# A change to a kernel

A Trainium2 kernel in raw Bass. Each change is traced through the code before it is run; then its result is given, and at the end why.

## The inputs

From the reference program:

~~~python
D_MODEL = 1024
BATCH = 1
SEQ = 256
DEPTH = 2
N_META = 16
CHUNK = 128
PAD = CHUNK - N_META
EPS = 1e-6
NEG_INF = -1e30
D_FF = 2816
FOX_HEADS = 8
FOX_DIM = 64
FOX_W = FOX_HEADS * FOX_DIM
GDN_HEADS = 4
GDN_DK = 128
GDN_DV = 128
GDN_CONV = 4
GDN_QKW = GDN_HEADS * GDN_DK
GDN_VW = GDN_HEADS * GDN_DV
GDN_QKV = 2 * GDN_QKW + GDN_VW
HYB_SIZES = (FOX_W, FOX_W, FOX_W, FOX_HEADS, GDN_QKV, GDN_HEADS, GDN_HEADS, GDN_VW)
HYB_IN = 3 * FOX_W + FOX_HEADS + GDN_QKV + 2 * GDN_HEADS + GDN_VW
MIX_W = FOX_W + GDN_VW
RWKV_HEAD = 64
RWKV_HEADS = D_MODEL // RWKV_HEAD
RWKV_DECAY_LORA = 64
RWKV_A_LORA = 64
RWKV_GATE_LORA = 160
RWKV_GN_EPS = 64e-5
_first_inputs = first_inputs
_narrow_inputs = first_inputs
ATTN_HEADS = 8
HEAD_DIM = 64
ATTN_W = ATTN_HEADS * 2 * HEAD_DIM
Q_BLOCK = 128
LRU_W = D_MODEL
LRU_BLOCKS = 8
LRU_BW = LRU_W // LRU_BLOCKS
LRU_C = 8.0
CONV_W = 4
N_BRANCH = 2
IN_COLS = 3 * ATTN_W + 2 * LRU_W + N_BRANCH * D_MODEL
PEER_HEADS = 8
N_KEYS = 128
def setup_inputs(seed=0):
    out = dict(first_inputs(seed))
    for name, value in second_inputs(seed + 1).items():
        if name != "x":
            out[name + "_2"] = value
    return out
def setup_inputs(seed=0):
    import zlib
    import numpy as np
    out = dict(_drawn_inputs(seed))
    spreads = {}
    factors = {'lambda_qk_2': 3.553,
     'subln_g_2': 29.877,
     'conv_b_2': 6.587,
     'gate_a_b_2': 23.674,
     'gate_x_b_2': 22.879}
    for name, (base, spread) in spreads.items():
        noise = np.random.default_rng([zlib.crc32(name.encode()), seed]).standard_normal(out[name].shape)
        drawn = base * np.exp(spread * noise) if base else spread * noise
        out[name] = __import__('jax').numpy.asarray(drawn.astype(out[name].dtype))
    for name, factor in factors.items():
        out[name] = (out[name] * factor).astype(out[name].dtype)
    return out
~~~

## The kernel

This version passes the check below. Parts that the changes do not touch are left out, as marked.

~~~python
import itertools
import math
from collections import namedtuple
from contextlib import ExitStack, contextmanager
import numpy as np
import concourse.bass as bass
from concourse import mybir
F32 = mybir.dt.float32
U32 = mybir.dt.uint32
ALU = mybir.AluOpType
ACT = mybir.ActivationFunctionType
AX = mybir.AxisListType.X
P = 128
D = 1024
KD = D // P
SEQ = 256
META = 16
T = SEQ + META
FF = 2816
KF = FF // P
EPS = 1e-6
# ... lines 22 to 24 left out
RWKV_H, RWKV_N = 16, 64
RWKV_PAIRS = RWKV_H // 2
GN_EPS = 64e-5
C = 64
NC = -(-T // C)
TP = NC * C
LEVELS = 6
TOK_TILES = [(0, P), (P, P), (2 * P, T - 2 * P)]
NEG = -1e30
REGION = 5632
SLOT = REGION // 2
def named(**items):
    return namedtuple("Named", items)(**items)
# ... lines 38 to 43 left out
VEC, NV = columns([
# ... lines 45 to 55 left out
NKEPT = CONST["ones64"][0]
def constant(cst, name, rows=slice(None), first=0, n=None):
    kept, early = cst
# ... lines 59 to 86 left out
    for name, first, heads, wide, value in (("sel", ROW_F, FOX_H, P, -8.0), ("sel_g64", ROW_A, GDN_H, C, 1.0),
                                            ("sel", ROW_A, GDN_H, P, 1.0), ("sel", ROW_B, GDN_H, P, 1.0),
                                            ("spread_one", 0, KD, P, 1.0), ("spread_two", 0, 2 * KD, P // 2, 1.0)):
# ... lines 90 to 112 left out
        sems = {n: ctx.enter_context(nc.semaphore(n)) for n in ("act_step", "dve_step", "pool_step") + names}
# ... lines 114 to 121 left out
class Weights:
    def __init__(self, nc, ctx):
        self.ring = ctx.enter_context(nc.sbuf_tensor("weight_ring", [P, 2 * REGION], F32))
        self.landed = [[ctx.enter_context(nc.semaphore(f"weights_landed_{r}{s}")) for s in range(2)] for r in range(2)]
    def slot(self, region, s, wide):
        at = region * REGION + s * SLOT
        return self.ring[:, at:at + wide]
    def first(self, eng, region, tile, wide):
# ... lines 130 to 136 left out
def vec(ctx_vec, name, first=0, n=None):
    at, wide = VEC[name]
    return ctx_vec[:, at + first:at + first + (wide if n is None else n)]
def square_tile(act, S, x, norm, m, done, cols):
    if m >= 2:
        act.wait_ge(S.summed, m - 1)
    to = norm.sums if m == 0 else norm.squares[:, m % 2, :]
# ... lines 144 to 152 left out
def norm_act(act, S, rs, bank):
    act.wait_ge(S.square_sum, 1)
    act.activation(rs, bank, ACT.Sqrt, bias=EPS, scale=1.0 / D).then_inc(S.root, 1)
# ... lines 156 to 158 left out
def head_sums(pe, cst, src, tiles, heads_per_tile, out, done):
    rows = KD * heads_per_tile
    for m in range(tiles):
        pick = constant(cst, ("pick_one", "pick_two")[heads_per_tile - 1], first=rows - heads_per_tile * (m + 1), n=rows)
        mm = pe.matmul(out[0:rows, :], pick, src[:, m, :], start=(m == 0), stop=(m == tiles - 1))
    mm.then_inc(done, 1)
def spread_head(pe, cst, rows, m, heads_per_tile, out):
    n = KD * heads_per_tile
    spread = constant(cst, ("spread_one", "spread_two")[heads_per_tile - 1], slice(0, n), m * P, P)
    return pe.matmul(out, spread, rows[0:n, :], start=True, stop=True)
NORM = ("square_sum", "root")
NEXT_NORM = ("squares", "summed", "scaled")
def gemm_pe(pe, w, region, count, halves, rhs, banks, ready, free, ktiles=KD, hidden=None):
    with pe.Fori(0, count // 2) as i:
        for s in range(2):
            pe.wait_ge(w.landed[region][s], 16 * (i + 1))
            wt = w.slot(region, s, halves * ktiles * P).rearrange("p (h k m) -> p h k m", h=halves, k=ktiles)
            for h in range(halves):
                pe.wait_ge(free, (2 * i + s) * halves + h + 1)
                for k in range(ktiles):
                    if hidden is not None and s == h == 0:
                        pe.wait_ge(hidden, k + 3)
                    mm = pe.matmul(banks[s * halves + h], wt[:, h, k, :], rhs[:, k, :],
                                   start=(k == 0), stop=(k == ktiles - 1))
                mm.then_inc(ready, 1)
def first_block(nc, a, w, x, xn, norm, late_const, cst, vcs, psum, psum_all):
    def const(name, rows=slice(None), first=0, n=None):
        return constant(cst, name, rows, first, n)
    ones, ident, ones64 = const("ones"), const("ident"), const("ones64")
    def pair_tiles(name, *lead):
        return lambda i: a[name][(*lead, i)]
    W2 = 2 * KD * P
    plan = [
        (pair_tiles("ffn_in", 0), W2), (pair_tiles("ffn_out", 0), FF),
# ... lines 193 to 199 stand in the diff
        w.rest(sp, g % 2, *plan[g], count, tile_ready, per)
        if cleared is not None:
            for sem in w.landed[cleared]:
                sp.sem_clear(sem)
# ... lines 204 to 210 stand in the diff
            rs = norm.rs[:, cols]
            with phase(nc, *NORM, *NEXT_NORM, "tile_ready", "bank_free", "gate_ready", "hidden_ready", "out_ready", "out_free", "consts",
                       shared=w.landed[(g + 1) % 2]) as (block, S):
                @block.sync
                def _(sp):
                    load_rest(sp, g, KF, S.tile_ready, 2, cleared=None)
                    load_rest(sp, g + 1, KD, S.out_ready, 1, cleared=g % 2)
                    if g == 0:
                        sp.wait_ge(late_const, 16 * 2)
                @block.tensor
                def _(pe):
                    norm_pe(pe, S, ones, norm, banks[7], cols)
                    gemm_pe(pe, w, g % 2, KF, 2, xn[:, :, cols], banks[0:4], S.tile_ready, S.bank_free)
# ... lines 224 to 229 stand in the diff
                            act.wait_ge(S.bank_free, 4 + 4 * i + 2 * s + 1)
                            act.activation(gate[:, s, :], gate[:, s, :], ACT.Silu).then_inc(S.gate_ready, 1)
                    squares_act(act, S, S.out_free, 2, cols)
                @block.vector
                def _(dve):
                    step = Steps(dve, S.dve_step)
                    dve.sem_inc(S.bank_free, 4)
                    dve.sem_inc(S.out_free, 2)
                    dve.sem_inc(S.hidden_ready, 2)
                    norm_dve(dve, S, step, rs)
                    with dve.Fori(0, KF // 2) as i:
                        for s in range(2):
                            up = hid[:, 2 * i + s, :]
                            dve.wait_ge(S.tile_ready, 4 * i + 2 * s + 1)
                            dve.wait_ge(S.hidden_ready, 2 * i + s + 1)
                            dve.tensor_tensor(gate[:, s, :], banks[2 * s], rs, ALU.mult).then_inc(S.bank_free, 1)
                            dve.wait_ge(S.tile_ready, 4 * i + 2 * s + 2)
                            dve.tensor_tensor(up, banks[2 * s + 1], rs, ALU.mult).then_inc(S.bank_free, 1)
                            dve.wait_ge(S.bank_free, 4 + 4 * i + 2 * s + 2)
                            dve.wait_ge(S.gate_ready, 2 * i + s + 1)
                            dve.tensor_tensor(up, up, gate[:, s, :], ALU.mult).then_inc(S.hidden_ready, 1)
                    add_back(dve, S, 0.5, banks[4:6], S.out_ready, S.out_free, cols, gain)
    def add_back(dve, S, scale, banks, ready, free, cols, gain):
        n = len(banks)
        for m in range(KD):
            dve.wait_ge(ready, m + 1)
            dve.scalar_tensor_tensor(out=x[:, m, cols], in0=banks[m % n], scalar=scale, in1=x[:, m, cols],
                                     op0=ALU.mult, op1=ALU.add).then_inc(free, 1)
            if gain is not None:
                dve.wait_ge(free, n + m + 1)
                dve.tensor_scalar(xn[:, m, cols], x[:, m, cols], gain[:, m:m + 1], None, ALU.mult).then_inc(S.scaled, 1)
# ... lines 261 to 276 left out
    def solve_pe(pe, S, c, groups, b, banks_of):
        def products(s, out, left, right, done):
            first = stream_columns(groups, s).start
# ... lines 280 to 302 left out
    def solve_dve(dve, S, step, c, groups, b, banks_of, beside=None):
# ... lines 304 to 335 left out
        sb = lambda k, shape: cx.enter_context(nc.sbuf_tensor(f"{name}_{k}", shape, F32))
        return named(NT=sb("NT", [P, n])[:, :], NL=sb("NL", [P, LEVELS, n]) if NL is None else NL[:, 0:LEVELS * n].rearrange("p (l n) -> p l n", l=LEVELS), X=sb("X", [P, n]), XT=sb("XT", [P, n]), Y=Y[:, 0:n])
    def hybrid(g):
        banks = [b[:, 0:T] for b in psum]
        NZ = 24
        PADC = CONV - 1
        with ExitStack() as cx:
# ... lines 343 to 345 left out
            rows = sb("rows", [P, TP])
            mixed = sb("mixed", [P, KD, T])
            cum = sb("cum", [64, TP])
# ... lines 349 to 353 left out
            with ExitStack() as c1:
                conv = c1.enter_context(nc.sbuf_tensor("conv_out", [P, 12, T], F32))
                wv = c1.enter_context(nc.sbuf_tensor("wv", [P, KD, 512], F32))
# ... lines 357 to 360 left out
                with phase(nc, *NORM, "tile_ready", "bank_free", "side_weights", "v_ready", "v_read", "rows_ready", "conv_ready", "silu_ready", "held",
                           "token_sums", "token_root", shared=w.landed[g % 2]) as (block, S):
                    @block.sync
                    def _(sp):
                        load_rest(sp, g, NZ // 2, S.tile_ready, 2)
# ... lines 366 to 705 left out
            with ExitStack() as c6:
# ... lines 707 to 713 left out
                with phase(nc, "forgets", "forgets_in", "biased", "fox_scores", "added", "shifted", "exps", "probs", "turned", "turned_in", "fox_out", "fox_read") as (block, S):
# ... lines 715 to 756 left out
                    def _(dve):
# ... lines 758 to 763 left out
                        def bias(n):
# ... lines 765 to 794 left out
                    def _(act):
                        def exps(u):
# ... lines 797 to 801 left out
                            last.then_inc(S.exps, 1)
                        for h in range(FOX_H):
                            act.wait_ge(S.forgets, h + 1)
                            act.activation(plain[:, h, :], psum[4 + h % 4][:, 0:T], ACT.Copy).then_inc(S.forgets_in, 1)
# ... lines 806 to 818 left out
            with phase(nc, *NEXT_NORM, "tile_ready", "bank_free", shared=w.landed[(g + 1) % 2]) as (block, S):
                @block.sync
                def _(sp):
                    load_rest(sp, g + 1, KD // 2, S.tile_ready, 2)
                @block.tensor
                def _(pe):
                    gemm_pe(pe, w, (g + 1) % 2, KD // 2, 2, mixed, banks[0:4], S.tile_ready, S.bank_free)
                @block.scalar
                def _(act):
                    squares_act(act, S, S.bank_free, 4, whole)
                @block.vector
# ... lines 830 to 1029 stand in the diff
                    G = RWKV_PAIRS
                    arc = sb("arc", [P, G, 2 * C], c4)
                    dup = {n: sb(f"{n}_dup", [P, G, 2, C], c4) for n in "bkv"}
                    tok = {n: sb(f"{n}_tok", [P, G, C], c4) for n in "bkv"}
                    rb, ak, rk = (sb(n, [P, G * C], c4) for n in ("arb_t", "aak_t", "ark_t"))
                    rhs, U, state, scaled = (sb(n, [P, G, C], c4) for n in ("rw_rhs", "rw_u", "rw_state", "rw_scaled"))
                    fac = sb("rw_fac", [P, 2, KD], c4)
# ... lines 1037 to 1041 left out
                    with phase(nc, *SOLVE, "dve_held", "chunk_in", "scores", "scores_read", "turned", "turned_in", "rhs_product", "rhs_ready", "u_product",
# ... lines 1043 to 1090 left out
                        def _(act):
                            with act.Fori(0, NC) as c:
                                for n, name in enumerate("bkv"):
                                    act.wait_ge(S.turned, 3 * c + n + 1)
                                    src = two(4 + 2 * (n % 2))
# ... lines 1096 to 1143 left out
                with phase(nc, "sums", "centred", "y_squares", "variances", "y_root", "y_inverse", "y_spread") as (block, S):
# ... lines 1145 to 1154 left out
                    def _(act):
                        act.wait_ge(S.centred, 1)
                        act.activation(sq[:, :, :], yt[:, :, tail], ACT.Square).then_inc(S.y_squares, 1)
                        act.wait_ge(S.variances, 1)
                        act.activation(inverse, tail_banks[7][0:RWKV_H, :], ACT.Sqrt, bias=GN_EPS, scale=1.0 / RWKV_N).then_inc(S.y_root, 1)
                    @block.vector
                    def _(dve):
                        step = Steps(dve, S.dve_step)
                        dve.wait_ge(S.sums, KD)
# ... lines 1164 to 1167 left out
                        dve.reciprocal(inverse, inverse).then_inc(S.y_inverse, 1)
# ... lines 1169 to 1178 left out
                with phase(nc, *NEXT_NORM, "tile_ready", "bank_free", shared=w.landed[(g + 3) % 2]) as (block, S):
                    @block.sync
                    def _(sp):
                        load_rest(sp, g + 3, KD // 2, S.tile_ready, 2)
                    @block.tensor
                    def _(pe):
                        gemm_pe(pe, w, (g + 3) % 2, KD // 2, 2, yt[:, :, tail], tail_banks[0:4], S.tile_ready, S.bank_free)
                    @block.scalar
                    def _(act):
                        squares_act(act, S, S.bank_free, 4, tail)
                    @block.vector
                    def _(dve):
                        dve.sem_inc(S.bank_free, 4)
                        add_back(dve, S, 1.0, tail_banks[0:4], S.tile_ready, S.bank_free, tail, vec(vcs, "ffn_norm", 3 * KD, KD))
# ... lines 1193 to 1200 stand in the diff
        @block.scalar
        def _(act):
            norm_act(act, S, rs, psum[7][:, 0:T - META])
        @block.tensor
        def _(pe):
            norm_pe(pe, S, ones, norm, psum[7][:, 0:T - META], tail)
        @block.vector
        def _(dve):
            step = Steps(dve, S.dve_step)
            gain = vec(vcs, "final_norm")
# ... lines 1211 to 1222 left out
PH, NKEYS, TOPK = 8, 128, 16
# ... lines 1224 to 1231 left out
def constants2():
# ... lines 1233 to 1236 left out
    bias = np.where(rel[:, None, :] >= 0, -8.0 * slopes[None, :, None] * rel[:, None, :], 8 * NEG)
# ... lines 1238 to 1243 left out
def second_block(nc, a, w, h, spare, cst, psum, psum_all):
    with ExitStack() as ctx:
        vcs = ctx.enter_context(nc.sbuf_tensor("vec2_sb", [P, NV2], F32))
# ... lines 1247 to 1251 left out
        banks = [b[:, 0:T2] for b in psum]
        W2 = 2 * KD * P
        def const(name):
            return constant(cst, name)
        def vec2(name, first=0, n=None):
# ... lines 1257 to 1294 left out
        with nc.Fori(0, DEPTH) as l:
            tile = {n: (lambda i, n=n: a[n][l, i]) for n in ("w_in2", "br_attn", "br_lru", "w_out2", "peer_q")}
            with ExitStack() as mixer:
# ... lines 1298 to 1306 left out
                with nc.sbuf_tensor("wv2", [P, KD, D], F32) as wv:
                    with phase(nc, "tile_ready", "bank_free", "vectors", "v_weights", "v_ready", "soft_exp", "soft_log", "lam_sums", "lam_exp",
                               "constants", shared=w.landed[0]) as (block, S):
                        @block.sync
                        def _(sp):
                            sp.dma_start(vcs[:, :], a["vec2"][l]).then_inc(S.vectors, 16)
                            w.first(sp, 0, tile["w_in2"], W2)
                            w.rest(sp, 0, tile["w_in2"], W2, NQK // 2, S.tile_ready, 2)
                            w.first(sp, 1, late_tile, W2)
# ... lines 1316 to 1387 left out
                        def _(sp):
                            w.rest(sp, 1, late_tile, W2, (NZ - NQK) // 2, S.late_ready, 1)
                            w.first(sp, 0, tile["br_attn"], W2)
# ... lines 1391 to 1508 left out
                        def _(sp):
                            sp.dma_start(wg[:, :, :, :], a["lru_w"][l]).then_inc(S.gate_weights, 16)
                            w.rest(sp, 0, tile["br_attn"], W2, KD // 2, S.branch_ready, 2)
                            w.first(sp, 1, tile["br_lru"], W2)
# ... lines 1513 to 1585 left out
                    with phase(nc, "tile_ready", "bank_free", shared=w.landed[region]) as (block, S):
                        @block.sync
                        def _(sp):
                            w.rest(sp, region, tile[name], W2, KD // 2, S.tile_ready, 2)
                            w.first(sp, 1 - region, tile[nxt], W2)
                        @block.tensor
                        def _(pe):
                            gemm_pe(pe, w, region, KD // 2, 2, src, banks[0:4], S.tile_ready, S.bank_free)
# ... lines 1594 to 1642 left out
                    def _(sp):
                        sp.dma_start(keys[:, :, :], a["sub_keys"][l]).then_inc(S.keys_in, 16)
                        w.rest(sp, 1, tile["peer_q"], W2, PH, S.query_ready, 1)
                        sp.wait_ge(S.keys_in, 16)
# ... lines 1647 to 1873 left out
def tiles_of(wt, halves=1):
# ... lines 1875 to 1885 left out
    rows = np.zeros((D, 96), hyb.dtype)
    rows[:, ROW_F:ROW_F + 8], rows[:, ROW_A:ROW_A + 4], rows[:, ROW_B:ROW_B + 4] = ff, ga, gb
    bias, alog = np.zeros((P, 1), hyb.dtype), np.zeros((P, 1), hyb.dtype)
# ... lines 1889 to 1909 left out
        "rwkv_r": tiles_of(f("rwkv_w_r")[0], 2), "rwkv_k": tiles_of(f("rwkv_w_k")[0], 2),
        "rwkv_v": tiles_of(f("rwkv_w_v")[0], 2), "rwkv_o": tiles_of(f("rwkv_w_o")[0], 2),
# ... lines 1912 to 1946 left out
        xn = ctx.enter_context(nc.sbuf_tensor("xn", [P, KD, T], F32))
        kept = ctx.enter_context(nc.sbuf_tensor("cst", [P, NKEPT], F32))
# ... lines 1949 to 1954 left out
            vcs = sb("vcs", [P, NV])[:, :]
# ... lines 1956 to 1970 left out
                def _(act):
                    act.dma_start(vcs, a["vec"]).then_inc(S.vec_in, 16)
                    act.wait_ge(S.x_in, 16 * 2)
                    for m in range(KD):
                        square_tile(act, S, x, norm, m, S.squares, whole)
                    act.wait_ge(S.vec_in, 16)
# ... lines 1977 to 1991 left out
            def _(sp):
                sp.dma_start(out, h).then_inc(S.stored, 16)
                sp.wait_ge(S.stored, 16)
# ... lines 1995 to 2009 left out
~~~

## The check

Each version is built for the chip and then run in the instruction-level simulator with its race detector on. The run must end, and the outputs must be finite and agree with the reference within bounds. A version can fail by a data race, a semaphore race, a deadlock, NaN or inf, wrong values, a read of memory that it has not written, or a refusal by the build. The simulator fills memory that was never written with NaN and refuses most reads of bytes that still belong to an earlier tile.

## Change 1, to the kernel above

~~~diff
--- before.py
+++ after.py
@@ -193,7 +193,7 @@
         (pair_tiles("hyb_in"), W2), (pair_tiles("hyb_out"), W2),
         (pair_tiles("ffn_in", 1), W2), (pair_tiles("ffn_out", 1), FF),
         (pair_tiles("ffn_in", 2), W2), (pair_tiles("ffn_out", 2), FF),
-        (pair_tiles("rwkv_r"), W2), (pair_tiles("rwkv_k"), W2), (pair_tiles("rwkv_v"), W2), (pair_tiles("rwkv_o"), W2),
+        (pair_tiles("rwkv_k"), W2), (pair_tiles("rwkv_v"), W2), (pair_tiles("rwkv_r"), W2), (pair_tiles("rwkv_o"), W2),
         (pair_tiles("ffn_in", 3), W2), (pair_tiles("ffn_out", 3), FF),
     ]
     def load_rest(sp, g, count, tile_ready, per, cleared=None):
@@ -204,7 +204,7 @@
         if g + 1 < len(plan):
             w.first(sp, (g + 1) % 2, *plan[g + 1])
     whole, tail = slice(0, T), slice(META, T)
-    def ffn(g, n, cols, gain):
+    def ffn(g, n, cols, gain, side_loads=()):
         wide = cols.stop - cols.start
         with nc.sbuf_tensor(f"hidden_{n}", [P, KF, wide], F32) as hid, nc.sbuf_tensor(f"gate_{n}", [P, 2, wide], F32) as gate:
             banks = [b[:, 0:wide] for b in psum]
@@ -224,6 +224,8 @@
                     gemm_pe(pe, w, (g + 1) % 2, KD, 1, hid, banks[4:6], S.out_ready, S.out_free, KF, hidden=S.hidden_ready)
                 @block.scalar
                 def _(act):
+                    for to, name in side_loads:
+                        act.dma_start(to, a[name]).then_inc(lora_in, 16)
                     norm_act(act, S, rs, banks[7])
                     with act.Fori(0, KF // 2) as i:
                         for s in range(2):
@@ -830,200 +832,234 @@
                 def _(dve):
                     dve.sem_inc(S.bank_free, 4)
                     add_back(dve, S, 1.0, banks[0:4], S.tile_ready, S.bank_free, whole, vec(vcs, "ffn_norm", KD, KD))
-    def rwkv(g):
+    rwkv_keep = named(**{n: [P, KD, T] for n in ("gate", "bonus")}, **{n: [P, KD, TP] for n in ("r", "k", "v", "a", "kk")},
+                      decay_end=[P, KD, NC], decay_mid=[P, KD, NC])
+    def lora_weights(kept):
+        flat = lambda t: t[:, :, :].rearrange("p m t -> p (m t)")
+        k, v, gate = flat(kept.k), flat(kept.v), flat(kept.gate)
+        rows = lambda t, n: t.rearrange("p (k m) -> p k m", m=n)
+        return named(w1=rows(v[:, 0:512], 64), g2=v[:, 512:1536], g2b=v[0:32, 1536:2560], a1=rows(k[:, 0:512], 64),
+                     w2a2=rows(k[0:64, 512:2560], D), g1=rows(gate[:, 0:KD * 160], 160))
+    def rwkv(g, kept, lora):
         banks = [b[:, 0:T] for b in psum]
         MU_R, MU_W, MU_K, MU_V, MU_A, MU_G = range(6)
+        FALL = math.exp(-0.5)
         with ExitStack() as cx:
             sb = lambda n, shape, where=cx: where.enter_context(nc.sbuf_tensor(n, shape, F32))
-            gate = sb("rw_gate", [P, KD, T])
-            bonus = sb("bonus", [P, KD, T])
-            r, k, v, a_, kk = (sb(n, [P, KD, TP]) for n in ("rw_r", "rw_k", "rw_v", "rw_a", "rw_kk"))
-            decay_end = sb("decay_end", [P, KD, NC])
-            decay_mid = sb("decay_mid", [P, KD, NC])
+            gate, bonus, r, k, v, a_, kk, decay_end, decay_mid = kept
             with ExitStack() as c0:
                 cum = sb("rw_cum", [P, KD, TP], c0)
                 xx = sb("xx", [P, KD, T], c0)
-                mix = [sb("mix_a", [P, KD, T], c0), sb("mix_b", [P, KD, T], c0)]
-                def mix_dve(dve, which, dst):
-                    mu = vec(vcs, "mu", which * KD, KD)
-                    for m in range(KD):
-                        last = dve.scalar_tensor_tensor(out=dst[:, m, :], in0=xx[:, m, :], scalar=mu[:, m:m + 1], in1=xn[:, m, :],
-                                                        op0=ALU.mult, op1=ALU.add)
-                    return last
-                with phase(nc, *NORM) as (block, S):
-                    @block.scalar
-                    def _(act):
-                        norm_act(act, S, norm.rs[:, :], banks[7])
+                mix_a, mix_b = sb("mix_a", [P, KD, T], c0), sb("mix_b", [P, KD, T], c0)
+                hw = bonus[0:64, 0:2, :]
+                temp = norm.squares
+                hg = temp[:, 0, :], temp[0:32, 1, :]
+                ring = norm.sums[:, :], norm.rs[:, :]
+                DECAY_OUT, RATE_OUT, GATE_IN, GATE_OUT, KK_SUM, RK_SUM, SIDE = 2, 10, 18, 20, 28, 36, 36
+                side_bank = lambda n: banks[4 + n % 4]
+                with phase(nc, *NORM, "mixed_w", "mixed_a", "mixed_k", "mixed_g", "mixed_v", "mixed_r", "side", "side_read", "k_ready", "k_free",
+                           "v_ready", "v_free", "r_ready", "r_free", "cum_ready", "exps", "grown_read", "kk_raw", "kk_squares", "kk_root", "kk_done",
+                           "rk_ready", "rk_sums", "rk_read", shared=(*w.landed[g % 2], lora_in)) as (block, S):
+                    @block.sync
+                    def _(sp):
+                        load_rest(sp, g, KD // 2, S.k_ready, 2)
+                        load_rest(sp, g + 1, KD // 2, S.v_ready, 2, cleared=g % 2)
+                        load_rest(sp, g + 2, KD // 2, S.r_ready, 2, cleared=(g + 1) % 2)
                     @block.tensor
                     def _(pe):
+                        def side_free(n):
+                            if n >= 4:
+                                pe.wait_ge(S.side_read, n - 3)
+                        def project(which, m, src, mixed, ready):
+                            region = (g + which) % 2
+                            if m % 2 == 0:
+                                pe.wait_ge(w.landed[region][m // 2 % 2], 16 * (m // 4 + 1))
+                            wt = w.slot(region, m // 2 % 2, W2).rearrange("p (h k m) -> p h k m", h=2, k=KD)
+                            for q in range(KD):
+                                if m == 0:
+                                    pe.wait_ge(mixed, q + 1)
+                                mm = pe.matmul(banks[m % 4], wt[:, m % 2, q, :], src[:, q, :], start=(q == 0), stop=(q == KD - 1))
+                            mm.then_inc(ready, 1)
+                        def sum_bonus(m):
+                            if m >= 4:
+                                pe.wait_ge(S.rk_read, m - 3)
+                            else:
+                                side_free(RK_SUM + m)
+                            pe.wait_ge(S.rk_ready, m + 1)
+                            pe.matmul(side_bank(RK_SUM + m), ones64, bonus[:, m, :], start=True, stop=True).then_inc(S.rk_sums, 1)
                         norm_pe(pe, S, ones, norm, banks[7], whole)
+                        pe.wait_ge(lora_in, 16 * len(lora))
+                        for n, (wt, src, mixed) in enumerate(((lora.w1, mix_a, S.mixed_w), (lora.a1, mix_b, S.mixed_a))):
+                            for q in range(KD):
+                                pe.wait_ge(mixed, q + 1)
+                                mm = pe.matmul(side_bank(n)[0:64, :], wt[:, q, :], src[:, q, :], start=(q == 0), stop=(q == KD - 1))
+                            mm.then_inc(S.side, 1)
+                        for which, first in enumerate((DECAY_OUT, RATE_OUT)):
+                            for m in range(KD):
+                                if m == 0:
+                                    pe.wait_ge(S.side_read, which + 1)
+                                side_free(first + m)
+                                pe.matmul(side_bank(first + m), lora.w2a2[:, which, m * P:(m + 1) * P], hw[:, which, :], start=True, stop=True).then_inc(S.side, 1)
+                        for m in range(KD):
+                            if m >= 4:
+                                pe.wait_ge(S.k_free, m - 3)
+                            project(0, m, mix_a, S.mixed_k, S.k_ready)
+                        for n, (m0, mn) in enumerate(((0, P), (P, 32))):
+                            side_free(GATE_IN + n)
+                            for q in range(KD):
+                                pe.wait_ge(S.mixed_g, q + 1)
+                                mm = pe.matmul(side_bank(GATE_IN + n)[0:mn, :], lora.g1[:, q, m0:m0 + mn], mix_b[:, q, :], start=(q == 0), stop=(q == KD - 1))
+                            mm.then_inc(S.side, 1)
+                        pe.wait_ge(S.side_read, GATE_OUT)
+                        for m in range(KD):
+                            side_free(GATE_OUT + m)
+                            pe.matmul(side_bank(GATE_OUT + m), lora.g2[:, m * P:(m + 1) * P], hg[0], start=True, stop=False)
+                            pe.matmul(side_bank(GATE_OUT + m), lora.g2b[:, m * P:(m + 1) * P], hg[1], start=False, stop=True).then_inc(S.side, 1)
+                        for m in range(KD):
+                            if m >= 4:
+                                pe.wait_ge(S.v_free, m - 3)
+                            else:
+                                pe.wait_ge(S.k_free, m + 5)
+                            project(1, m, mix_a, S.mixed_v, S.v_ready)
+                            side_free(KK_SUM + m)
+                            pe.wait_ge(S.kk_squares, m + 1)
+                            pe.matmul(side_bank(KK_SUM + m), ones64, temp[:, m % 2, :], start=True, stop=True).then_inc(S.side, 1)
+                        for m in range(KD):
+                            if m >= 4:
+                                pe.wait_ge(S.r_free, m - 3)
+                            else:
+                                pe.wait_ge(S.v_free, m + 5)
+                            project(2, m, mix_b, S.mixed_r, S.r_ready)
+                            if m:
+                                sum_bonus(m - 1)
+                        sum_bonus(KD - 1)
                     @block.vector
                     def _(dve):
                         step = Steps(dve, S.dve_step)
+                        def blend(which, dst, mixed):
+                            mu = vec(vcs, "mu", which * KD, KD)
+                            for m in range(KD):
+                                dve.scalar_tensor_tensor(out=dst[:, m, :], in0=xx[:, m, :], scalar=mu[:, m:m + 1], in1=xn[:, m, :],
+                                                         op0=ALU.mult, op1=ALU.add).then_inc(mixed, 1)
+                        def sum_decay(ms):
+                            chunks = lambda t: t[:, ms, :].rearrange("p m (c i) -> p (m c) i", i=C)
+                            flat = lambda t: t[:, ms, :].rearrange("p m c -> p (m c)").unsqueeze(2)
+                            for m in range(ms.start, ms.stop):
+                                dve.wait_ge(S.side_read, DECAY_OUT + m + 1)
+                                last = dve.tensor_tensor_scan(r[:, m, :], const("reset_all"), cum[:, m, :], 0.0, ALU.mult, ALU.add)
+                            step(last)
+                            step(dve.tensor_copy(flat(decay_mid), chunks(r)[:, :, C // 2 - 1:C // 2]))
+                            step(dve.tensor_tensor(chunks(r), chunks(r), flat(decay_mid).to_broadcast([P, (ms.stop - ms.start) * NC, C]), ALU.subtract))
+                            dve.tensor_copy(flat(decay_end), chunks(r)[:, :, C - 1:C])
+                            step(dve.tensor_tensor(cum[:, ms, :], r[:, ms, :], cum[:, ms, :], ALU.subtract))
+                            dve.sem_inc(S.cum_ready, 1)
+                        def take_key(m):
+                            dve.wait_ge(S.k_ready, m + 1)
+                            dve.wait_ge(S.side_read, RATE_OUT + m + 1)
+                            dve.tensor_scalar(kk[:, m, 0:T], banks[m % 4], vec(vcs, "k_k", m, 1), None, ALU.mult).then_inc(S.kk_raw, 1)
+                            step(dve.tensor_scalar(temp[:, m % 2, :], a_[:, m, 0:T], -1.0, vec(vcs, "k_a", m, 1), ALU.add, ALU.mult))
+                            dve.scalar_tensor_tensor(out=k[:, m, 0:T], in0=temp[:, m % 2, :], scalar=1.0, in1=banks[m % 4], op0=ALU.add, op1=ALU.mult).then_inc(S.k_free, 1)
+                            dve.wait_ge(S.exps, m + 1)
+                            dve.tensor_tensor(a_[:, m, 0:T], a_[:, m, 0:T], ring[m % 2], ALU.mult)
+                            dve.wait_ge(S.k_free, m + 1)
+                            step(dve.tensor_scalar(bonus[:, m, :], k[:, m, 0:T], vec(vcs, "r_k", m, 1), None, ALU.mult))
+                            dve.tensor_tensor(k[:, m, 0:T], k[:, m, 0:T], ring[m % 2], ALU.mult).then_inc(S.grown_read, 1)
+                        def take_bonus(m):
+                            dve.wait_ge(S.rk_sums, m + 1)
+                            dve.tensor_tensor(bonus[:, m, :], side_bank(RK_SUM + m), v[:, m, 0:T], ALU.mult).then_inc(S.rk_read, 1)
                         norm_dve(dve, S, step, norm.rs[:, :])
                         gain = vec(vcs, "mix_norm", KD, KD)
                         for m in range(KD):
                             last = dve.scalar_tensor_tensor(out=xn[:, m, :], in0=x[:, m, :], scalar=gain[:, m:m + 1], in1=norm.rs[:, :],
                                                             op0=ALU.mult, op1=ALU.mult)
                         step(last)
-                        dve.tensor_tensor(xx[:, :, 1:T], xn[:, :, 0:T - 1], xn[:, :, 1:T], ALU.subtract)
                         dve.tensor_scalar(xx[:, :, 0:1], xn[:, :, 0:1], -1.0, None, ALU.mult)
-                        for t in (r, k, v, a_, kk, cum):
+                        step(dve.tensor_tensor(xx[:, :, 1:T], xn[:, :, 0:T - 1], xn[:, :, 1:T], ALU.subtract))
+                        blend(MU_W, mix_a, S.mixed_w)
+                        blend(MU_A, mix_b, S.mixed_a)
+                        for t in (a_, kk, cum):
                             last = dve.memset(t[:, :, T:TP], 0.0)
                         step(last)
-                        step(mix_dve(dve, MU_R, mix[0]))
-                with ExitStack() as c1:
-                    w1 = norm.squares[:, :, :].rearrange("p n t -> p (n t)")[:, 0:KD * 64].rearrange("p (k m) -> p k m", k=KD)
-                    a1 = sb("a1", [P, KD, 64], c1)
-                    g1 = sb("g1", [P, KD, 160], c1)
-                    w2a2 = sb("w2a2", [64, 2, D], c1)
-                    g2 = sb("g2", [P, D], c1)
-                    g2b = bonus[0:32, 4:8, :].rearrange("p m t -> p (m t)")[:, 0:D]
-                    loads = ((w1, "rwkv_w1"), (a1[:, :, :], "rwkv_a1"), (g1[:, :, :], "rwkv_g1"), (w2a2[:, :, :], "rwkv_w2a2"),
-                             (g2[:, :], "rwkv_g2a"), (g2b, "rwkv_g2b"))
-                    for n, (dst, which) in enumerate(((r, MU_K), (k, MU_V), (v, MU_W))):
-                        src, nxt = mix[n % 2], mix[(n + 1) % 2]
-                        with phase(nc, "tile_ready", "bank_free", "lora_loads", shared=w.landed[(g + n) % 2]) as (block, S):
-                            @block.sync
-                            def _(sp):
-                                load_rest(sp, g + n, KD // 2, S.tile_ready, 2)
-                            @block.scalar
-                            def _(act):
-                                mine = loads[2 * n:2 * n + 2]
-                                act.wait_ge(S.tile_ready, 2)
-                                for to, name in mine:
-                                    act.dma_start(to, a[name]).then_inc(S.lora_loads, 16)
-                                act.wait_ge(S.lora_loads, 16 * len(mine))
-                            @block.tensor
-                            def _(pe):
-                                gemm_pe(pe, w, (g + n) % 2, KD // 2, 2, src, banks[0:4], S.tile_ready, S.bank_free)
-                            @block.vector
-                            def _(dve):
-                                dve.sem_inc(S.bank_free, 4)
-                                step = Steps(dve, S.dve_step)
-                                step(mix_dve(dve, which, nxt))
-                                with dve.Fori(0, KD // 4) as i:
-                                    for b in range(4):
-                                        dve.wait_ge(S.tile_ready, 4 * i + b + 1)
-                                        dve.tensor_copy(dst[:, 4 * i + b, 0:T], banks[b]).then_inc(S.bank_free, 1)
-                    hw, hg = bonus[0:64, 0:2, :], bonus[:, 2:4, :]
-                    with phase(nc, "hidden", "hidden_in", "mixed_a", "mixed_g", "out_tile", "out_read", "kk_raw") as (block, S):
-                        @block.tensor
-                        def _(pe):
-                            src = (mix[1], mix[0], mix[1])
-                            for n, (wt, m0, mn) in enumerate(((w1, 0, 64), (a1, 0, 64), (g1, 0, P), (g1, P, 32))):
-                                if n == 1:
-                                    pe.wait_ge(S.mixed_a, 1)
-                                if n == 2:
-                                    pe.wait_ge(S.mixed_g, 1)
-                                for q in range(KD):
-                                    mm = pe.matmul(banks[n][0:mn, :], wt[:, q, m0:m0 + mn], src[min(n, 2)][:, q, :], start=(q == 0), stop=(q == KD - 1))
-                                mm.then_inc(S.hidden, 1)
-                            for n in range(3 * KD):
-                                which, m = n // KD, n % KD
-                                if m == 0:
-                                    pe.wait_ge(S.hidden_in, (1, 2, 4)[which])
-                                if n >= 4:
-                                    pe.wait_ge(S.out_read, n - 3)
-                                ms = slice(m * P, (m + 1) * P)
-                                o = banks[4 + n % 4]
-                                if which < 2:
-                                    mm = pe.matmul(o, w2a2[:, which, ms], hw[:, which, :], start=True, stop=True)
-                                else:
-                                    pe.matmul(o, g2[:, ms], hg[:, 0, :], start=True, stop=False)
-                                    mm = pe.matmul(o, g2b[:, ms], hg[0:32, 1, :], start=False, stop=True)
-                                mm.then_inc(S.out_tile, 1)
-                        @block.vector
-                        def _(dve):
-                            mix_dve(dve, MU_A, mix[0]).then_inc(S.mixed_a, 1)
-                            dve.wait_ge(S.hidden, 1)
-                            mix_dve(dve, MU_G, mix[1]).then_inc(S.mixed_g, 1)
+                        dve.wait_ge(S.side, 1)
+                        blend(MU_K, mix_a, S.mixed_k)
+                        sum_decay(slice(0, 4))
+                        sum_decay(slice(4, 8))
+                        dve.wait_ge(S.side, 2)
+                        blend(MU_G, mix_b, S.mixed_g)
+                        dve.wait_ge(S.k_ready, 1)
+                        step(dve.memset(k[:, :, T:TP], 0.0))
+                        for m in range(KD):
+                            take_key(m)
+                        dve.wait_ge(S.k_ready, KD)
+                        blend(MU_V, mix_a, S.mixed_v)
+                        dve.wait_ge(S.side, GATE_OUT)
+                        blend(MU_R, mix_b, S.mixed_r)
+                        dve.wait_ge(S.grown_read, KD)
+                        for m in range(KD):
+                            dve.wait_ge(S.kk_root, m + 1)
+                            if m == 0:
+                                dve.memset(v[:, :, T:TP], 0.0)
+                                step(dve.memset(r[:, :, T:TP], 0.0))
+                            step(dve.reciprocal(ring[m % 2], ring[m % 2]))
+                            step(dve.tensor_tensor(kk[:, m, 0:T], kk[:, m, 0:T], ring[m % 2], ALU.mult))
+                            dve.sem_inc(S.kk_done, 1)
+                            step(dve.tensor_tensor(a_[:, m, 0:T], a_[:, m, 0:T], kk[:, m, 0:T], ALU.mult))
+                            last = dve.scalar_tensor_tensor(out=kk[:, m, 0:T], in0=kk[:, m, 0:T], scalar=-1.0, in1=cum[:, m, 0:T], op0=ALU.mult, op1=ALU.mult)
+                        step(last)
+                        for m in range(KD):
+                            dve.wait_ge(S.r_ready, m + 1)
+                            dve.tensor_tensor(bonus[:, m, :], banks[m % 4], bonus[:, m, :], ALU.mult).then_inc(S.rk_ready, 1)
+                            dve.tensor_tensor(r[:, m, 0:T], banks[m % 4], r[:, m, 0:T], ALU.mult).then_inc(S.r_free, 1)
+                            if m:
+                                take_bonus(m - 1)
+                        take_bonus(KD - 1)
+                        dve.wait_ge(S.rk_read, KD)
+                        dve.wait_ge(S.r_free, KD)
+                    @block.scalar
+                    def _(act):
+                        step = Steps(act, S.act_step)
+                        norm_act(act, S, norm.rs[:, :], banks[7])
+                        for n, f in enumerate((ACT.Tanh, ACT.Copy)):
+                            act.wait_ge(S.side, n + 1)
+                            act.activation(hw[:, n, :], side_bank(n)[0:64, :], f).then_inc(S.side_read, 1)
+                        for first, to, bias in ((DECAY_OUT, cum, "w0"), (RATE_OUT, a_, "a0")):
                             for m in range(KD):
-                                last = dve.tensor_scalar(kk[:, m, 0:T], k[:, m, 0:T], vec(vcs, "k_k", m, 1), None, ALU.mult)
-                            last.then_inc(S.kk_raw, 1)
-                            dve.wait_ge(S.kk_raw, 1)
-                        @block.scalar
-                        def _(act):
-                            for n, (o, f) in enumerate(((hw[:, 0, :], ACT.Tanh), (hw[:, 1, :], ACT.Copy), (hg[:, 0, :], ACT.Sigmoid), (hg[0:32, 1, :], ACT.Sigmoid))):
-                                act.wait_ge(S.hidden, n + 1)
-                                act.activation(o, banks[n][0:o.shape[0], :], f).then_inc(S.hidden_in, 1)
-                            for n in range(3 * KD):
-                                which, m = n // KD, n % KD
-                                act.wait_ge(S.out_tile, n + 1)
-                                o = (cum[:, m, 0:T], a_[:, m, 0:T], gate[:, m, :])[which]
-                                if which < 2:
-                                    act.activation(o, banks[4 + n % 4], ACT.Sigmoid, bias=vec(vcs, ("w0", "a0")[which], m, 1)).then_inc(S.out_read, 1)
-                                else:
-                                    act.activation(o, banks[4 + n % 4], ACT.Copy).then_inc(S.out_read, 1)
-                with ExitStack() as c2:
-                    tmp = sb("rw_tmp", [P, KD, TP], c2)
-                    with phase(nc, "kk_squares", "kk_sums", "kk_root", "kk_inverse", "kk_spread", "rk_ready", "rk_sums", "rk_read", "log_ready", "grown", "shifted", "exps") as (block, S):
-                        @block.vector
-                        def _(dve):
-                            step = Steps(dve, S.dve_step)
-                            for m in range(KD):
-                                last = dve.tensor_scalar(tmp[:, m, 0:T], a_[:, m, 0:T], -1.0, vec(vcs, "k_a", m, 1), ALU.add, ALU.mult)
-                            step(last)
-                            step(dve.scalar_tensor_tensor(out=k[:, :, 0:T], in0=tmp[:, :, 0:T], scalar=1.0, in1=k[:, :, 0:T], op0=ALU.add, op1=ALU.mult))
-                            for m in range(KD):
-                                last = dve.scalar_tensor_tensor(out=tmp[:, m, 0:T], in0=r[:, m, 0:T], scalar=vec(vcs, "r_k", m, 1), in1=k[:, m, 0:T],
-                                                                op0=ALU.mult, op1=ALU.mult)
-                            last.then_inc(S.rk_ready, 1)
-                            dve.wait_ge(S.kk_root, 1)
-                            dve.reciprocal(mix[1][0:RWKV_H, 0, :], mix[1][0:RWKV_H, 0, :]).then_inc(S.kk_inverse, 1)
-                            for m in range(KD):
-                                dve.wait_ge(S.rk_sums, m + 1)
-                                dve.tensor_tensor(bonus[:, m, :], banks[m], v[:, m, 0:T], ALU.mult).then_inc(S.rk_read, 1)
-                            for m in range(KD):
-                                dve.wait_ge(S.kk_spread, m + 1)
-                                last = dve.tensor_tensor(kk[:, m, 0:T], banks[m], kk[:, m, 0:T], ALU.mult)
-                            step(last)
-                            step(dve.tensor_tensor(a_[:, :, 0:T], a_[:, :, 0:T], kk[:, :, 0:T], ALU.mult))
-                            step(dve.tensor_scalar(tmp[:, :, :], cum[:, :, :], -math.exp(-0.5), None, ALU.mult))
-                            for m in range(KD):
-                                last = dve.tensor_tensor_scan(cum[:, m, :], const("reset_all"), tmp[:, m, :], 0.0, ALU.mult, ALU.add)
-                            step(last)
-                            chunks = lambda t: t[:, :, :].rearrange("p m (c i) -> p (m c) i", i=C)
-                            mid = chunks(cum)[:, :, C // 2 - 1:C // 2]
-                            flat = lambda t: t[:, :, :].rearrange("p m c -> p (m c)").unsqueeze(2)
-                            step(dve.tensor_copy(flat(decay_mid), mid))
-                            step(dve.tensor_tensor(chunks(cum), chunks(cum), flat(decay_mid).to_broadcast([P, KD * NC, C]), ALU.subtract))
-                            step(dve.tensor_copy(flat(decay_end), chunks(cum)[:, :, C - 1:C]))
-                            dve.tensor_tensor(tmp[:, :, :], cum[:, :, :], tmp[:, :, :], ALU.subtract).then_inc(S.shifted, 1)
-                            dve.wait_ge(S.exps, 1)
-                            step(dve.scalar_tensor_tensor(out=kk[:, :, :], in0=kk[:, :, :], scalar=-1.0, in1=tmp[:, :, :], op0=ALU.mult, op1=ALU.mult))
-                            dve.sem_inc(S.grown, 1)
-                            dve.wait_ge(S.exps, 2)
-                            dve.tensor_tensor(a_[:, :, :], a_[:, :, :], tmp[:, :, :], ALU.mult)
-                            step(dve.tensor_tensor(k[:, :, :], k[:, :, :], tmp[:, :, :], ALU.mult))
-                            dve.wait_ge(S.exps, 3)
-                            step(dve.tensor_tensor(r[:, :, :], r[:, :, :], cum[:, :, :], ALU.mult))
-                        @block.scalar
-                        def _(act):
-                            act.activation(mix[0][:, :, :], kk[:, :, 0:T], ACT.Square).then_inc(S.kk_squares, 1)
-                            act.wait_ge(S.kk_sums, 1)
-                            act.activation(mix[1][0:RWKV_H, 0, :], banks[7][0:RWKV_H, :], ACT.Sqrt, bias=EPS).then_inc(S.kk_root, 1)
-                            act.wait_ge(S.shifted, 1)
-                            act.activation(decay_mid[:, :, :], decay_mid[:, :, :], ACT.Exp)
-                            act.activation(decay_end[:, :, :], decay_end[:, :, :], ACT.Exp)
-                            act.activation(tmp[:, :, :], tmp[:, :, :], ACT.Exp).then_inc(S.exps, 1)
-                            act.wait_ge(S.grown, 1)
-                            act.activation(tmp[:, :, :], cum[:, :, :], ACT.Exp, scale=-1.0).then_inc(S.exps, 1)
-                            act.wait_ge(S.exps, 2)
-                            act.activation(cum[:, :, :], cum[:, :, :], ACT.Exp).then_inc(S.exps, 1)
-                        @block.tensor
-                        def _(pe):
-                            pe.wait_ge(S.kk_squares, 1)
-                            head_sums(pe, cst, mix[0], KD, 2, banks[7], S.kk_sums)
-                            pe.wait_ge(S.rk_ready, 1)
-                            for m in range(KD):
-                                if m == 7:
-                                    pe.wait_ge(S.kk_root, 1)
-                                pe.matmul(banks[m], ones64, tmp[:, m, 0:T], start=True, stop=True).then_inc(S.rk_sums, 1)
-                            pe.wait_ge(S.kk_inverse, 1)
-                            for m in range(KD):
-                                pe.wait_ge(S.rk_read, m + 1)
-                                spread_head(pe, cst, mix[1][:, 0, :], m, 2, banks[m]).then_inc(S.kk_spread, 1)
+                                act.wait_ge(S.side, first + m + 1)
+                                act.activation(to[:, m, 0:T], side_bank(first + m), ACT.Sigmoid, bias=vec(vcs, bias, m, 1)).then_inc(S.side_read, 1)
+                        for m in range(KD):
+                            act.wait_ge(S.cum_ready, m // 4 + 1)
+                            if m >= 2:
+                                act.wait_ge(S.grown_read, m - 1)
+                            step(act.activation(ring[m % 2], r[:, m, 0:T], ACT.Exp, scale=FALL))
+                            act.activation(cum[:, m, 0:T], cum[:, m, 0:T], ACT.Exp, scale=-FALL)
+                            act.activation(r[:, m, 0:T], r[:, m, 0:T], ACT.Exp, scale=-FALL).then_inc(S.exps, 1)
+                        act.activation(decay_mid[:, :, :], decay_mid[:, :, :], ACT.Exp, scale=-FALL)
+                        act.activation(decay_end[:, :, :], decay_end[:, :, :], ACT.Exp, scale=-FALL)
+                        act.wait_ge(S.k_free, KD)
+                        for n in range(2):
+                            act.wait_ge(S.side, GATE_IN + n + 1)
+                            act.activation(hg[n], side_bank(GATE_IN + n)[0:hg[n].shape[0], :], ACT.Sigmoid).then_inc(S.side_read, 1)
+                        for m in range(KD):
+                            act.wait_ge(S.side, GATE_OUT + m + 1)
+                            act.activation(gate[:, m, :], side_bank(GATE_OUT + m), ACT.Copy).then_inc(S.side_read, 1)
+                        def square_key(m):
+                            if m >= 2:
+                                act.wait_ge(S.side, KK_SUM + m - 1)
+                            act.wait_ge(S.kk_raw, m + 1)
+                            act.activation(temp[:, m % 2, :], kk[:, m, 0:T], ACT.Square).then_inc(S.kk_squares, 1)
+                        square_key(0)
+                        act.wait_ge(S.grown_read, KD)
+                        for m in range(KD):
+                            act.wait_ge(S.v_ready, m + 1)
+                            act.activation(v[:, m, 0:T], banks[m % 4], ACT.Copy).then_inc(S.v_free, 1)
+                            if m + 1 < KD:
+                                square_key(m + 1)
+                            act.wait_ge(S.side, KK_SUM + m + 1)
+                            if m >= 2:
+                                act.wait_ge(S.kk_done, m - 1)
+                            act.activation(ring[m % 2], side_bank(KK_SUM + m), ACT.Sqrt, bias=EPS).then_inc(S.kk_root, 1)
+                            act.sem_inc(S.side_read, 1)
+                        act.wait_ge(S.v_free, KD)
             with ExitStack() as c3:
                 yt = v
                 with ExitStack() as c4:
@@ -1193,8 +1229,13 @@
     ffn(0, 0, whole, vec(vcs, "mix_norm", 0, KD))
     hybrid(2)
     ffn(4, 1, whole, vec(vcs, "ffn_norm", 2 * KD, KD))
-    ffn(6, 2, whole, None)
-    rwkv(8)
+    with ExitStack() as late:
+        kept = type(rwkv_keep)(*(late.enter_context(nc.sbuf_tensor(f"rw_{n}", shape, F32)) for n, shape in zip(rwkv_keep._fields, rwkv_keep)))
+        lora_in = late.enter_context(nc.semaphore("lora_in"))
+        lora = lora_weights(kept)
+        ffn(6, 2, whole, None, ((lora.w1, "rwkv_w1"), (lora.a1, "rwkv_a1"), (lora.g1, "rwkv_g1"), (lora.w2a2, "rwkv_w2a2"),
+                                (lora.g2, "rwkv_g2a"), (lora.g2b, "rwkv_g2b")))
+        rwkv(8, kept, lora)
     ffn(12, 3, tail, None)
     rs = norm.rs[:, tail]
     with phase(nc, *NORM) as (block, S):
~~~

### Trace

1. The hunks in order.
 - `plan`: entries 8 to 10 become k, v, r.
 - `ffn`: new `side_loads`, as DMAs on the ACT queue that increment `lora_in`.
 - `rwkv`: its results move to `kept`. LoRA weights are views of k, v and gate. Six old phases become one that uses banks 0-3 for k/v/r, banks 4-7 for side products, `norm.squares` as `temp`, and `norm.sums`/`norm.rs` as `ring`. The phase runs three `load_rest` calls and about thirty semaphores.
 - Caller: allocates `kept` and `lora_in` around `ffn(6)` and `rwkv(8)`.

2. Plan order. `project(which)` uses region `(g + which) % 2`: k is generation 8 in region 0, v is 9 in region 1, r is 10 in region 0. Output still uses g+3 = 11. The names agree with the new order.

3. Views and space. v, flattened, has 8·320 = 2560 columns: w1 0:512, g2 512:1536, g2b 1536:2560. k holds a1 0:512 and w2a2 512:2560, which is 2·1024. gate holds 1280 of 2176 columns. In `rwkv` the old a1, g1, w2a2 and g2 disappear. In `ffn(6)` kept adds 2·8704 + 5·10240 + 320 = 68928 bytes beside hidden and gate of 26112 bytes, less than the old mixing phase held with kept, cum, xx, two mixes and the LoRA tiles. The six names are written by DMA, and PE waits `16 * len(lora)` = 96, the whole total.

4. Are LoRA bytes overwritten while PE reads them? The k pad memset follows `dve.wait_ge(S.k_ready, 1)`, and the k projection follows every a1 and w2a2 matmul on PE; the Trainium skill's TensorE page says matmuls complete in program order. gate is written after `S.side` reaches 21, past both g1 products. v is written after `v_ready`, past the g2 products. Closed.

5. hw lies in `bonus[0:64, 0:2]`. `take_key(1)` overwrites `bonus[:, 1]`, which all eight RATE products read, yet of `side_read` it waits only for 12. It also waits for `k_ready >= 2`, which comes from matmuls after RATE 7, so the overwrite is ordered.

6. Side counts. ACT increments: 2 + 8 + 8 + 2 + 8 + 8 = 36. `side_free(n)` waits for n-3, the read of n-4 on the same bank: n=4 waits 1, n=28 waits 25, n=39 waits 36. Bank 7 at n=3 follows `mixed_w`, hence the norm's root. Counts agree.

7. `act.sem_inc(S.side_read, 1)` after Sqrt is not a completion signal. Can PE overwrite the bank early? KK m>=4 also waits `kk_squares >= m + 1`. ACT issues that square after its iteration m-2 wait `kk_done >= m - 3`, which DVE gives only after `kk_root` m-3, the Sqrt's own completion for m-4. RK 0 to 3 wait `rk_ready`, after all eight roots. Closed by those waits.

8. ring and temp. First trip: exp into `ring[0]` follows `cum_ready`, after the norm reads. m=2 waits `grown_read` 1; m=7 waits 6. Sqrt starts after `grown_read` 8, and m>=2 waits `kk_done` m-1. `temp[:, m % 2]` is rewritten by ACT after `k_free` 8; hg is replaced by squares after GATE_OUT 7 was waited; square 2 waits side 29, KK 0. No overlap remains.

9. Values. Old shifted decay was -FALL(r-s); now `cum = r - cum` and `scale=-FALL`. The growing factor is exp(FALL·r). The pads of cum are zero before the scan, and the pads of r, k, v, a and kk end at zero. bonus takes k before the growth factor. `ones64` replaces head sums and spread. These agree.

10. Progress. W and A mixes, then decay and rate, feed k; `take_key` consumes exps as ACT makes them; G needs `k_free` 8; v needs ACT after `grown_read` 8; r needs `v_free` and `mixed_r`, which DVE blends before its kk loop. No cycle appears.

11. Weight semaphores. PE waits `landed[region][m // 2 % 2]` at `16 * (m // 4 + 1)`: 16, 16, 32, 32 for m=0, 2, 4, 6. k leaves `landed[0]` at 32, 32. `load_rest(sp, g + 1, ..., cleared=g % 2)` runs `sp.sem_clear(sem)` on them and then `w.first` for r into region 0. Is the clear after PE's k waits? The refills of v depend on `v_ready`, so that side is ordered.

12. Is the clear before PE's wait for r? `project(2, 0)` waits `landed[0][0] >= 16` in the same phase. PE's last link to SP is v piece 3 landing, waited at m=6. SP issues that DMA before it reaches the clear, so the landing proves nothing about the clear. The other waits before the r wait, `v_free >= 5` and the KK ones, come from ACT. `mixed_r` comes from DVE and stands after the landed wait.

13. The old 32 therefore satisfies the r wait if SP is late with the clear. In `ffn` the cleared region is next awaited in another phase; here no phase boundary intervenes. The body of `w.rest` is left out, but a wait there on all `v_ready` would still not order PE behind the clear. After that PE could read region 0 before the r tile lands.

14. Weighing. Data accesses, counts and progress close. What remains is a clear unordered with a later wait that stale increments can meet. In the likely timing SP clears well before PE finishes v, so a detector that follows only the satisfied increments could accept it. The forecast is a semaphore race on `w.landed[0]`, held with moderate confidence.

Verdict before the run: it fails with a semaphore race (chance of passing: 47 in 100).

### Result

The version failed with a semaphore race.

~~~text
SemaphoreRace: PE (I-4218) waits for semaphore $100 weights_landed_00 >= 16 but is not ordered after SP (I-3881) (cleared it to 0), which can make it false again: on hardware the wait may pass before that, after it, or never.
~~~

## Trying a fix

Steps 12 and 13 found this. The message's PE wait for `weights_landed_00` >= 16 is the one in `project(2, 0)`, and its SP clear is the one made by `load_rest(sp, g + 1, ..., cleared=g % 2)`. One repair is to give PE a wait on an increment that SP makes after that clear.

~~~diff
--- before.py
+++ after.py
@@ -860,9 +860,10 @@
                 with phase(nc, *NORM, "mixed_w", "mixed_a", "mixed_k", "mixed_g", "mixed_v", "mixed_r", "side", "side_read", "k_ready", "k_free",
                            "v_ready", "v_free", "r_ready", "r_free", "cum_ready", "exps", "grown_read", "kk_raw", "kk_squares", "kk_root", "kk_done",
-                           "rk_ready", "rk_sums", "rk_read", shared=(*w.landed[g % 2], lora_in)) as (block, S):
+                           "rk_ready", "rk_sums", "rk_read", "landed_cleared", shared=(*w.landed[g % 2], lora_in)) as (block, S):
                     @block.sync
                     def _(sp):
                         load_rest(sp, g, KD // 2, S.k_ready, 2)
                         load_rest(sp, g + 1, KD // 2, S.v_ready, 2, cleared=g % 2)
+                        sp.sem_inc(S.landed_cleared, 1)
                         load_rest(sp, g + 2, KD // 2, S.r_ready, 2, cleared=(g + 1) % 2)
                     @block.tensor
@@ -930,4 +931,6 @@
                             else:
                                 pe.wait_ge(S.v_free, m + 5)
+                            if m == 0:
+                                pe.wait_ge(S.landed_cleared, 1)
                             project(2, m, mix_b, S.mixed_r, S.r_ready)
                             if m:
~~~

SP increments `landed_cleared` after both clears of region 0, and PE waits for it before its first r wait, so 32 left by k can no longer satisfy that wait. SP likely needs only `v_ready` counts that PE has already given, so no cycle should form. The clear of region 1 is next awaited in another phase. The risks are one more semaphore and a second fault in this large phase that the first one hid. Chance of passing: 80 in 100.

The patched version passed the check.

The run confirms the missing link between SP's clear and PE's r wait, and shows no second fault; the patched version was not run on a chip. The patch cures the fault. PE waits for nothing that it could do without: `w.first` for r comes after the clears, and PE needs r's first tile before `project(2, 0)` anyway. The patch costs one semaphore. That SP needs only `v_ready` counts already given was a guess at the left-out `w.rest`.

## Why change 1 failed

A wait for at least a count holds on what it finds, so a semaphore that is cleared and awaited again needs a link from the clear to the second wait, unless that wait asks for more than any count reached before the clear. This follows from the meaning of `sem_clear` and `wait_ge`. Before the change the three projections ran in separate phases, so the two uses of region 0 never shared one.

By the message, on hardware the wait may pass before the clear. If it does, PE could read a slot before r's tile has landed, so a late SP could harm a chip run as well. Not run.

The trace in hindsight. Steps 11 to 13 decided it. The result settles step 14's doubt: the checker does not accept likely timing. Step 12's claim that SP issues the last v piece before it reaches the clear, and step 13's on a wait for all `v_ready`, lean on `w.rest`, whose body is left out; step 13 says so.

Step 14 named no second fault, and the patched version passed with the rest of the phase unchanged, which agrees with the counts and the progress argument of steps 6 and 10.

To carry over. When phases are merged so that one semaphore is cleared and awaited again within one phase, check that the later wait is ordered after the clear, or that its threshold is above every count left from before.
